# A change to a kernel

A Trainium2 kernel in Tile for eight cores. Each change is traced through the code before it is run; then its result is given, and at the end why.

## The inputs

From the reference program:

~~~python
D_MODEL = 2048
BATCH = 1
SEQ = 512
DEPTH = 1
P_DIM = 256
CHUNK = 64
MIX_WIDTH = D_MODEL
MLSTM_WIDTH = MIX_WIDTH // 2
MLSTM_HEADS = 8
MLSTM_HEAD_DIM = MLSTM_WIDTH // MLSTM_HEADS
QK_CONV = 4
POOL_WIDTH = MIX_WIDTH - MLSTM_WIDTH
POOL_WINDOWS = (2, 4, 8, 16)
POOL_GROUPS = len(POOL_WINDOWS)
POOL_GROUP_WIDTH = POOL_WIDTH // POOL_GROUPS
D_FF = 4 * D_MODEL
IN_COLS = 4 * MLSTM_WIDTH + 2 * MLSTM_HEADS + POOL_WIDTH
SPLITS = [MLSTM_WIDTH, 2 * MLSTM_WIDTH, 3 * MLSTM_WIDTH, 4 * MLSTM_WIDTH,
          4 * MLSTM_WIDTH + MLSTM_HEADS, 4 * MLSTM_WIDTH + 2 * MLSTM_HEADS]
EPS = 1e-6
kernel_name = "hybrid_mlstm_pool_stream_block"
_drawn_inputs = setup_float32
def setup_float32(seed: int = 0) -> dict:
    key = jax.random.key(0)
    ks = jax.random.split(key, 24)
    H = MLSTM_HEADS
    nrm = lambda k, shape, s: jax.random.normal(k, shape, jnp.float32) * s
    gain = lambda k, shape: 1.0 + 0.05 * jax.random.normal(k, shape, jnp.float32)
    f_bias = jnp.linspace(3.0, 6.0, H, dtype=jnp.float32)
    b_gates = jnp.concatenate([
        nrm(ks[3], (DEPTH, H), 0.1),
        f_bias[None, :] + nrm(ks[4], (DEPTH, H), 0.1)], axis=-1)
    return {
        "x": nrm(ks[0], (BATCH, SEQ, D_MODEL), 1.0),
        "p": nrm(ks[1], (DEPTH, BATCH, SEQ, P_DIM), 1.0),
        "w_in": nrm(ks[2], (DEPTH, D_MODEL, IN_COLS), D_MODEL ** -0.5),
        "b_gates": b_gates,
        "w_qk_conv": nrm(ks[5], (DEPTH, QK_CONV, 2 * MLSTM_WIDTH), QK_CONV ** -0.5),
        "g_mlstm": gain(ks[6], (DEPTH, MLSTM_WIDTH)),
        "w_pool": nrm(ks[7], (DEPTH, POOL_GROUPS, POOL_GROUP_WIDTH, POOL_GROUP_WIDTH), POOL_GROUP_WIDTH ** -0.5),
        "pool_scale": gain(ks[8], (DEPTH, POOL_WIDTH)),
        "w_out": nrm(ks[9], (DEPTH, MIX_WIDTH, D_MODEL), MIX_WIDTH ** -0.5),
        "g_mix_pre": gain(ks[10], (DEPTH, D_MODEL)),
        "g_mix_post": gain(ks[11], (DEPTH, D_MODEL)),
        "w_ff1": nrm(ks[12], (DEPTH, D_MODEL, D_FF), D_MODEL ** -0.5),
        "w_ff2": nrm(ks[13], (DEPTH, D_FF, D_MODEL), D_FF ** -0.5),
        "g_ff_pre": gain(ks[14], (DEPTH, D_MODEL)),
        "g_ff_post": gain(ks[15], (DEPTH, D_MODEL)),
        "w_ple_proj": nrm(ks[16], (DEPTH, P_DIM, D_MODEL), P_DIM ** -0.5),
        "w_ple_gate": nrm(ks[17], (DEPTH, D_MODEL, D_MODEL), D_MODEL ** -0.5),
        "g_ple_gate": gain(ks[18], (DEPTH, D_MODEL)),
        "g_ple_post": gain(ks[19], (DEPTH, D_MODEL)),
    }
def setup_float32(seed=0):
    import zlib
    import numpy as np
    out = dict(_drawn_inputs(seed))
    spreads = {}
    factors = {'g_mlstm': 3.085, 'g_ple_gate': 5.804}
    for name, (base, spread) in spreads.items():
        noise = np.random.default_rng([zlib.crc32(name.encode()), seed]).standard_normal(out[name].shape)
        drawn = base * np.exp(spread * noise) if base else spread * noise
        out[name] = __import__('jax').numpy.asarray(drawn.astype(out[name].dtype))
    for name, factor in factors.items():
        out[name] = (out[name] * factor).astype(out[name].dtype)
    return out
def setup_inputs():
    return {k: jnp.asarray(v).astype(jnp.bfloat16) for k, v in setup_float32(0).items()}
~~~

## The kernel

This version passes the check below.

~~~python
import numpy as np
import ml_dtypes
import concourse.bass as bass
import concourse.tile as tile
from concourse import mybir
BF = mybir.dt.bfloat16
F32 = mybir.dt.float32
ACT = mybir.ActivationFunctionType
ALU = mybir.AluOpType
ALL8 = ("core_a", "core_b", "hbm")
EPS = 1e-6
D = 2048
GRP = [list(range(8))]
WINDOWS = (2, 4, 8, 16)
def input_shard_spec():
    return {
        "w_ff1": (None, None, ALL8),
        "w_ff2": (None, ALL8, None),
    }
def const_f32():
    i = np.arange(128)
    ident = np.eye(128, dtype=np.float32)
    tri = np.concatenate([(i[:, None] <= i[None, :]).astype(np.float32), np.ones((128, 128), np.float32)], 1)
    grp = ((i[:, None] % 32) == (i[None, :] % 32)).astype(np.float32) / D
    return np.concatenate([ident, tri, grp], 1)
def const_bf():
    i = np.arange(128)
    ident = np.eye(128, dtype=np.float32)
    mask = np.where(i[:, None] <= i[None, :], 0.0, -1e30).astype(np.float32)
    j = np.arange(32)
    sel = [((j[None, :] // 16 == t) & (j[None, :] % 16 == i[:, None] % 16)).astype(np.float32) for t in range(2)]
    return np.concatenate([ident, mask] + sel, 1).astype(ml_dtypes.bfloat16)
def pool_table():
    i = np.arange(128)
    tabs = []
    for c in range(8):
        w = WINDOWS[c // 2]
        d = i[None, :] - i[:, None]
        band = ((d >= 0) & (d < w)).astype(np.float64)
        eye = np.eye(128)
        first = band / np.minimum(i + 1, w)[None, :] - eye
        diag = band / w - eye
        off = ((d + 128 >= 0) & (d + 128 < w)).astype(np.float64) / w
        tabs.append(np.concatenate([first, diag, off], 1))
    return np.concatenate(tabs, 0).astype(ml_dtypes.bfloat16)
def kernel(tc, ins, outs):
    nc = tc.nc
    out = outs[0]
    pid = nc.partition_id()
    PE, V, S, G, SP = nc.tensor, nc.vector, nc.scalar, nc.gpsimd, nc.sync
    cf_d = nc.inline_tensor(const_f32(), name="cf_tab")
    cb_d = nc.inline_tensor(const_bf(), name="cb_tab")
    pt_d = nc.inline_tensor(pool_table(), name="pool_tab")
    x2 = ins["x"][0]
    p2 = ins["p"][0, 0]
    w_in = ins["w_in"][0].rearrange("(kt p) c -> p kt c", p=128)
    w_out = ins["w_out"][0]
    w_ff1 = ins["w_ff1"][0].rearrange("(kt p) c -> p kt c", p=128)
    w_ff2 = ins["w_ff2"][0].rearrange("(kt p) c -> p kt c", p=128)
    w_gate = ins["w_ple_gate"][0].rearrange("(kt p) c -> p kt c", p=128)
    w_pp = ins["w_ple_proj"][0].rearrange("(kt p) c -> p kt c", p=128)
    S.preload_act_table_set("natural_log_exp_and_others")
    with (
        tc.sbuf_pool(name="fix", bufs=1) as fix,
        tc.sbuf_pool(name="reg", bufs=1) as reg,
        tc.sbuf_pool(name="wrk", bufs=2) as wrk,
        tc.sbuf_pool(name="snd", bufs=3) as sndp,
        tc.psum_pool(name="mm", bufs=4) as mmp,
        tc.psum_pool(name="tp", bufs=2) as tpp,
        tc.psum_pool(name="sm", bufs=2) as smp,
    ):
        def mm(name):
            return mmp.tile([128, 512], F32, name=name, tag="mm")
        def sm(shape, name):
            return smp.tile(shape, F32, name=name, tag="sm")
        KB = 1024
        xt = [reg.tile([128, D], BF, name=f"x{i}", offset=4 * KB * i) for i in range(4)]
        xnT = [reg.tile([128, 16, 256], BF, name=f"xnT{h}", offset=16 * KB + 8 * KB * h) for h in range(2)]
        wqk = reg.tile([128, 16, 256], BF, name="wqk", offset=32 * KB)
        wnat = reg.tile([128, 16, 400], BF, name="wnat", offset=40 * KB)
        junk = reg.tile([128, D], BF, name="junk", offset=40 * KB + 12800)
        FT0 = 40 * KB + 12800 + 4096
        wpp = reg.tile([128, 2, D], BF, name="wpp", offset=FT0)
        WO0 = FT0 + 8 * KB
        wop = reg.tile([128, 2, D], BF, name="wop", offset=WO0)
        F10 = WO0 + 8 * KB
        wf1 = reg.tile([128, 16, 1024], BF, name="wf1", offset=F10)
        cf = fix.tile([128, 512], F32, name="cf")
        cb = fix.tile([128, 320], BF, name="cb")
        rows = fix.tile([64, 128], BF, name="rows")
        bg = fix.tile([128, 16], BF, name="bg")
        gml = fix.tile([128, 128], BF, name="gml")
        ptab = fix.tile([128, 3, 128], BF, name="ptab")
        wpl = fix.tile([128, 256], BF, name="wpl")
        woh = fix.tile([128, D], BF, name="woh")
        xo = [fix.tile([128, 512], BF, name=f"xo{h}") for h in range(2)]
        po = [fix.tile([32, 256], BF, name=f"po{h}") for h in range(2)]
        gbc = {g: fix.tile([128, 512], BF, name="bc_" + g) for g in ("g_mix_post", "g_ff_post", "g_ple_post")}
        V.memset(rows[:], 0.0)
        for lt in range(2):
            SP.dma_start(out=xt[lt][:], in_=x2[128 * lt:128 * lt + 128, :])
        S.dma_start(out=cb[:], in_=cb_d[:, :])
        S.dma_start(out=rows[0:16, :], in_=ins["g_mix_pre"][0].rearrange("(r c) -> r c", c=128))
        S.dma_start(out=rows[16:32, :], in_=ins["g_ff_pre"][0].rearrange("(r c) -> r c", c=128))
        S.dma_start(out=rows[32:48, :], in_=ins["g_ple_gate"][0].rearrange("(r c) -> r c", c=128))
        for j in range(2):
            SP.dma_start(out=wqk[:, :, 128 * j:128 * j + 128], in_=w_in[:, :, bass.ds(pid * 128 + 1024 * j, 128)])
        G.dma_start(out=rows[48:52, :], in_=ins["w_qk_conv"][0][:, bass.ds(pid * 128, 128)])
        G.dma_start(out=rows[52:56, :], in_=ins["w_qk_conv"][0][:, bass.ds(pid * 128 + 1024, 128)])
        G.dma_start(
            out=rows[56:58, :],
            in_=ins["pool_scale"][0].rearrange("(r c) -> r c", c=128)[bass.ds((pid // 2) * 2, 2), :],
        )
        G.dma_start(out=cf[:], in_=cf_d[:, :])
        G.dma_start(out=bg[:], in_=ins["b_gates"][0:1, :].to_broadcast([128, 16]))
        G.dma_start(out=gml[:], in_=ins["g_mlstm"][0:1, bass.ds(pid * 128, 128)].to_broadcast([128, 128]))
        G.dma_start(out=ptab[:], in_=pt_d[bass.ds(pid * 128, 128), :].rearrange("p (a b) -> p a b", a=3))
        G.dma_start(out=wpl[:], in_=ins["w_pool"][0].rearrange("g c d -> (g c) d")[bass.ds(pid * 128, 128), :])
        for lt in range(2, 4):
            SP.dma_start(out=xt[lt][:], in_=x2[128 * lt:128 * lt + 128, :])
        SP.dma_start(out=wnat[:, :, 0:128], in_=w_in[:, :, bass.ds(pid * 128 + 2048, 128)])
        SP.dma_start(out=wnat[:, :, 128:144], in_=w_in[:, :, 4096:4112])
        SP.dma_start(out=wnat[:, :, 144:272], in_=w_in[:, :, bass.ds(pid * 128 + 4112, 128)])
        SP.dma_start(out=wnat[:, :, 272:400], in_=w_in[:, :, bass.ds(pid * 128 + 3072, 128)])
        SP.dma_start(out=wop[:], in_=w_out[bass.ds((pid // 2) * 256 + 1024, 256), :].rearrange("(k p) c -> p k c", p=128))
        SP.dma_start(out=woh[:], in_=w_out[bass.ds(pid * 128, 128), :])
        for h in range(2):
            for n in range(4):
                SP.dma_start(out=xo[h][32 * n:32 * n + 32, :], in_=x2[bass.ds(pid * 32 + 256 * h, 32), 512 * n:512 * n + 512])
            SP.dma_start(out=po[h][:], in_=p2[bass.ds(pid * 32 + 256 * h, 32), :])
        for gname in gbc:
            for n in range(4):
                SP.dma_start(out=gbc[gname][32 * n:32 * n + 32, :], in_=ins[gname][0:1, 512 * n:512 * n + 512].to_broadcast([32, 512]))
        SP.dma_start(out=wpp[:], in_=w_pp)
        for q in range(4):
            SP.dma_start(out=wf1[:, 4 * q:4 * q + 4, :], in_=w_ff1[:, 4 * q:4 * q + 4, :])
        identb, maskb = cb[:, 0:128], cb[:, 128:256]
        sel = [cb[:, 256:288], cb[:, 288:320]]
        identf, trif, grpf = cf[:, 0:128], cf[:, 128:384], cf[:, 384:512]
        onesq = fix.tile([128, 128], F32, name="onesq")
        V.memset(onesq[:], 1.0)
        epst = fix.tile([128, 1], F32, name="epst")
        V.memset(epst[:], EPS)
        gT = fix.tile([128, 64], F32, name="gT")
        gps = tpp.tile([128, 64], BF, name="gps", tag="tp")
        PE.transpose(gps[:], rows[:], cb[0:64, 0:64])
        V.tensor_copy(gT[:], gps[:])
        def rsqrt_col(dst, src, scale):
            S.activation(dst, src, ACT.Ln, bias=epst[:], scale=scale)
            S.activation(dst, dst, ACT.Exp, scale=-0.5)
        xrs = fix.tile([128, 4, 2], F32, name="xrs")
        RB = [wrk.tile([128, 256], F32, name=f"RB{h}", tag="rl") for h in range(2)]
        def x_tr(lt):
            h, l2 = lt // 2, lt % 2
            for b in range(2):
                tp = tpp.tile([128, 8, 128], BF, name="xtp", tag="tp")
                for k in range(8):
                    PE.transpose(tp[:, k, :], xt[lt][:, (8 * b + k) * 128:(8 * b + k) * 128 + 128], identb)
                V.tensor_tensor(
                    xnT[h][:, 8 * b:8 * b + 8, l2 * 128:l2 * 128 + 128], tp[:],
                    gT[:, 8 * b:8 * b + 8].unsqueeze(2).to_broadcast([128, 8, 128]), ALU.mult)
        def x_stat(lt):
            S.activation(junk[:], xt[lt][:], ACT.Square, accum_out=xrs[:, lt, 0:1])
            rsqrt_col(xrs[:, lt, 0:1], xrs[:, lt, 0:1], 1.0 / D)
            V.tensor_scalar(xrs[:, lt, 1:2], xrs[:, lt, 0:1], -1.0, None, ALU.mult)
        def x_bcast(h):
            ps = sm([128, 256], "rbp")
            for l2 in range(2):
                dg = wrk.tile([128, 128], F32, name="dg", bufs=1)
                V.tensor_scalar(dg[:], identf, xrs[:, 2 * h + l2, 0:1], None, ALU.mult)
                PE.matmul(ps[:, 128 * l2:128 * l2 + 128], lhsT=onesq[:], rhs=dg[:], start=True, stop=True)
            S.activation(RB[h][:], ps[:], ACT.Copy)
        qkr = fix.tile([128, 2, 3 + 512], F32, name="qkr")
        V.memset(qkr[:, :, 0:3], 0.0)
        qkT = fix.tile([128, 2, 512], BF, name="qkT")
        v1 = fix.tile([128, 4, 129], BF, name="v1")
        V.memset(v1[:, :, 128:129], 1.0)
        un = fix.tile([128, 4, 128], BF, name="un")
        acol = fix.tile([128, 4], F32, name="acol")
        carry = fix.tile([1, 2], F32, name="carry")
        Wp = fix.tile([128, D], BF, name="Wp")
        r1 = [fix.tile([128, 4, 2, 512], BF, name=f"rcv{h}") for h in range(2)]
        hna = [fix.tile([128, 8, 512], BF, name=f"hna{h}") for h in range(2)]
        def sigmoid_inplace(t):
            V.tensor_scalar(t, t, 1e18, 1.0, ALU.min, ALU.add)
            S.activation(t, t, ACT.Ln)
            S.activation(t, t, ACT.Exp, scale=-1.0)
        go = [wrk.tile([128, 2, 128], F32, name=f"go{h}", bufs=1) for h in range(2)]
        gcol = [wrk.tile([128, 2, 2], F32, name=f"gcol{h}", bufs=1) for h in range(2)]
        def qk_proj(h):
            c0 = 256 * h
            qk = mm("qk")
            for j in range(2):
                for kt in range(16):
                    PE.matmul(qk[:, 256 * j:256 * j + 256], lhsT=wqk[:, kt, 128 * j:128 * j + 128], rhs=xnT[h][:, kt, :],
                              start=(kt == 0), stop=(kt == 15))
            V.tensor_tensor(qkr[:, :, 3 + c0:3 + c0 + 256], qk[:].rearrange("p (j t) -> p j t", j=2),
                            RB[h][:].unsqueeze(1).to_broadcast([128, 2, 256]), ALU.mult)
            z = wrk.tile([128, 2, 256], F32, name="z", bufs=1)
            for j in range(2):
                w0 = 48 + 4 * j
                V.tensor_scalar(z[:, j, :], qkr[:, j, c0 + 3:c0 + 259], gT[:, w0 + 3:w0 + 4], None, ALU.mult)
                for k in range(3):
                    V.scalar_tensor_tensor(z[:, j, :], qkr[:, j, c0 + k:c0 + k + 256], gT[:, w0 + k:w0 + k + 1], z[:, j, :], ALU.mult, ALU.add)
            sg = wrk.tile([128, 2, 256], F32, name="sg", bufs=1)
            S.activation(sg[:], z[:], ACT.Exp, scale=-1.0)
            sigmoid_inplace(sg[:])
            V.tensor_tensor(qkT[:, :, c0:c0 + 256], z[:], sg[:], ALU.mult)
        def vg_proj(lt):
            h, l2 = lt // 2, lt % 2
            pn = mm("pn")
            for kt in range(16):
                PE.matmul(pn[:, 0:144], lhsT=xnT[h][:, kt, 128 * l2:128 * l2 + 128], rhs=wnat[:, kt, 0:144],
                          start=(kt == 0), stop=(kt == 15))
            gt = wrk.tile([128, 16], F32, name="gt")
            V.scalar_tensor_tensor(gt[:], pn[:, 128:144], xrs[:, lt, 0:1], bg[:], ALU.mult, ALU.add)
            V.tensor_copy(gcol[h][:, l2, 0:1], gt[:, bass.ds(pid, 1)])
            V.tensor_copy(gcol[h][:, l2, 1:2], gt[:, bass.ds(pid + 8, 1)])
            S.activation(v1[:, lt, 0:128], pn[:, 0:128], ACT.Copy, scale=xrs[:, lt, 0:1])
        def uo_proj(lt):
            h, l2 = lt // 2, lt % 2
            pn = mm("pn")
            for kt in range(16):
                PE.matmul(pn[:, 0:256], lhsT=xnT[h][:, kt, 128 * l2:128 * l2 + 128], rhs=wnat[:, kt, 144:400],
                          start=(kt == 0), stop=(kt == 15))
            V.tensor_scalar(un[:, lt, :], pn[:, 0:128], xrs[:, lt, 0:1], None, ALU.mult)
            g = go[h][:, l2, :]
            S.activation(g, pn[:, 128:256], ACT.Exp, scale=xrs[:, lt, 1:2])
            sigmoid_inplace(g)
            V.tensor_tensor(g, g, gml[:], ALU.mult)
        hT = [fix.tile([128, 2, 8, 16], BF, name=f"hT{h}") for h in range(2)]
        pT = [fix.tile([128, 2, 8, 16], BF, name=f"pT{h}") for h in range(2)]
        def perm_dst(t, l2):
            return t[:, :, 4 * l2:4 * l2 + 4, :].rearrange("p t s i -> p s t i")
        Mbs, Pts, nms, expms, hhs = [None] * 2, [None] * 2, [None] * 4, [None] * 2, [None] * 4
        def gate_rows(h):
            ax = wrk.tile([128, 2], F32, name="ax")
            lf = wrk.tile([128, 2], F32, name="lf")
            S.activation(ax[:], gcol[h][:, :, 1], ACT.Abs)
            S.activation(ax[:], ax[:], ACT.Exp, scale=-1.0)
            S.activation(ax[:], ax[:], ACT.Ln, bias=1.0)
            V.scalar_tensor_tensor(lf[:], gcol[h][:, :, 1], 0.0, ax[:], ALU.min, ALU.subtract)
            rp = sm([1, 512], "rp")
            PE.matmul(rp[:, 0:256], lhsT=lf[:, 0:1], rhs=trif[:, 0:256], start=True, stop=False)
            PE.matmul(rp[:, 128:256], lhsT=lf[:, 1:2], rhs=trif[:, 0:128], start=False, stop=True)
            for l2 in range(2):
                PE.matmul(rp[:, 256 + 128 * l2:384 + 128 * l2], lhsT=gcol[h][:, l2, 0:1], rhs=identf, start=True, stop=True)
            brow = wrk.tile([1, 256], F32, name="brow", bufs=1)
            Mrow = wrk.tile([1, 256], F32, name="Mrow", bufs=1)
            V.tensor_scalar(brow[:], rp[:, 0:256], 0.0 if h == 0 else carry[:, 0:1], None, ALU.add)
            ar = wrk.tile([1, 256], F32, name="ar", bufs=1)
            V.tensor_tensor(ar[:], rp[:, 256:512], brow[:], ALU.subtract)
            V.tensor_tensor_scan(Mrow[:], ar[:], ar[:], 0.0 if h == 0 else carry[:, 1:2], ALU.max, ALU.max)
            nM = wrk.tile([1, 256], F32, name="nM", bufs=1)
            V.tensor_scalar(nM[:], Mrow[:], -1.0, None, ALU.mult)
            bm = wrk.tile([1, 256], F32, name="bm", bufs=1)
            V.tensor_tensor(bm[:], brow[:], Mrow[:], ALU.add)
            if h == 0:
                V.tensor_copy(carry[:, 0:1], brow[:, 255:256])
                V.tensor_copy(carry[:, 1:2], Mrow[:, 255:256])
            return ar, nM, bm
        def gate_cols(h, ar, nM, bm):
            cp = sm([128, 4], "cp")
            for l2 in range(2):
                PE.matmul(cp[:, l2:l2 + 1], lhsT=ar[:, 128 * l2:128 * l2 + 128], rhs=onesq[0:1, 0:1], start=True, stop=True)
                PE.matmul(cp[:, 2 + l2:3 + l2], lhsT=bm[:, 128 * l2:128 * l2 + 128], rhs=onesq[0:1, 0:1], start=True, stop=True)
            V.tensor_copy(acol[:, 2 * h:2 * h + 2], cp[:, 0:2])
            expms[h] = wrk.tile([128, 2], F32, name="expm")
            S.activation(expms[h][:], cp[:, 2:4], ACT.Exp, scale=-1.0)
            Mb = mm("Mb")
            PE.matmul(Mb[:, 0:256], lhsT=onesq[0:1, :], rhs=nM[:], start=True, stop=True)
            PE.matmul(Mb[:, 256:512], lhsT=onesq[0:1, :], rhs=nM[:], start=True, stop=False)
            PE.matmul(Mb[:, 256:512].rearrange("p (a b) -> p a b", a=2), lhsT=identb,
                      rhs=maskb.unsqueeze(1).to_broadcast([128, 2, 128]), start=False, stop=True)
            Mbs[h] = Mb
        def scores(h):
            c0, Mb = 256 * h, Mbs[h]
            Pts[h] = []
            for jt in range(2 * h + 2):
                W = wrk.tile([128, 256], F32, name="W")
                sp = mm("sp")
                P = wrk.tile([128, 256], BF, name=f"P{jt}", bufs=1)
                lo = 0
                if jt < 2 * h:
                    S.activation(W[:], Mb[:, 0:256], ACT.Exp, bias=acol[:, jt:jt + 1])
                elif jt == 2 * h:
                    S.activation(W[:, 0:128], Mb[:, 256:384], ACT.Exp, bias=acol[:, jt:jt + 1])
                    S.activation(W[:, 128:256], Mb[:, 128:256], ACT.Exp, bias=acol[:, jt:jt + 1])
                else:
                    lo = 128
                    S.activation(W[:, 128:256], Mb[:, 384:512], ACT.Exp, bias=acol[:, jt:jt + 1])
                PE.matmul(sp[:, lo:256], lhsT=qkT[:, 1, 128 * jt:128 * jt + 128], rhs=qkT[:, 0, c0 + lo:c0 + 256], start=True, stop=True)
                V.scalar_tensor_tensor(P[:, lo:256], sp[:, lo:256], 128.0 ** -0.5, W[:, lo:256], ALU.mult, ALU.mult)
                Pts[h].append(P)
        def numer(lt):
            h, l2 = lt // 2, lt % 2
            nm = mm("nm")
            for jt in range(lt + 1):
                PE.matmul(nm[:, 0:129], lhsT=Pts[h][jt][:, 128 * l2:128 * l2 + 128], rhs=v1[:, jt, :], start=(jt == 0), stop=(jt == lt))
            dn = wrk.tile([128, 1], F32, name="dn")
            V.scalar_tensor_tensor(dn[:], nm[:, 128:129], -1.0, expms[h][:, l2:l2 + 1], ALU.mult, ALU.max)
            V.tensor_tensor(dn[:], nm[:, 128:129], dn[:], ALU.max)
            V.reciprocal(dn[:], dn[:])
            ss = wrk.tile([128, 1], F32, name="hss")
            jk = wrk.tile([128, 128], BF, name="jk")
            S.activation(jk[:], nm[:, 0:128], ACT.Square, scale=dn[:], accum_out=ss[:])
            rsqrt_col(ss[:], ss[:], 1.0 / 128)
            V.tensor_tensor(ss[:], ss[:], dn[:], ALU.mult)
            hh = wrk.tile([128, 128], BF, name="hh")
            V.scalar_tensor_tensor(hh[:], nm[:, 0:128], ss[:], go[h][:, l2, :], ALU.mult, ALU.mult)
            hhs[lt] = hh
        def h_tr(lt):
            h, l2 = lt // 2, lt % 2
            tp = tpp.tile([128, 128], BF, name="htp", tag="tp")
            PE.transpose(tp[:], hhs[lt][:], identb)
            V.tensor_copy(perm_dst(hT[h], l2), tp[:].rearrange("p (s t i) -> p s t i", s=4, t=2))
        def pooling(lt):
            h, l2 = lt // 2, lt % 2
            pp = mm("pp")
            PE.matmul(pp[:, 0:128], lhsT=un[:, lt, :], rhs=ptab[:, 0 if lt == 0 else 1, :], start=True, stop=(lt == 0))
            if lt > 0:
                PE.matmul(pp[:, 0:128], lhsT=un[:, lt - 1, :], rhs=ptab[:, 2, :], start=False, stop=True)
            S.activation(perm_dst(pT[h], l2), pp[:, 0:128].rearrange("p (s t i) -> p s t i", s=4, t=2), ACT.Copy)
        def make_wp():
            tp = tpp.tile([128, 2, 128], BF, name="wtp", tag="tp")
            wT = wrk.tile([128, 2, 128], BF, name="wT")
            for k in range(2):
                PE.transpose(tp[:, k, :], wpl[:, 128 * k:128 * k + 128], identb)
                V.tensor_scalar(wT[:, k, :], tp[:, k, :], gT[:, 56 + k:57 + k], None, ALU.mult)
            for n in range(4):
                ps = mm("wps")
                for k in range(2):
                    PE.matmul(ps[:], lhsT=wT[:, k, :], rhs=wop[:, k, 512 * n:512 * n + 512], start=(k == 0), stop=(k == 1))
                S.activation(Wp[:, 512 * n:512 * n + 512], ps[:], ACT.Copy)
        def exchange(h, produce, stream, between=None):
            between = between or {}
            with tc.collective(replica_groups=GRP, shared_outs=[r1[h][:]], sems=1, stream=stream) as cc:
                (sem,) = cc.sems
                total = 0
                for n in range(4):
                    snd = sndp.tile([128, 2, 512], BF, name="snd")
                    for t in range(2):
                        ps = mm("ps")
                        produce(n, t, ps)
                        if t == 0:
                            S.activation(snd[:, t, :], ps[:], ACT.Copy)
                        else:
                            V.tensor_copy(snd[:, t, :], ps[:])
                        if t == 1:
                            total += cc.remote_dma_broadcast_einops(
                                r1[h][:, n, :, :], snd[:], remote_sem=sem,
                                rearrange="R (S i) t f -> S (R i) t f", sizes={"i": 16})
                        if 2 * n + t in between:
                            between[2 * n + t]()
                cc.wait_inc(sem, total, acquire=[r1[h][:]])
        def gather(h, mine, stream):
            with tc.collective(replica_groups=GRP, shared_outs=[hna[h][:]], sems=1, stream=stream) as cc:
                (sem,) = cc.sems
                inc = cc.remote_dma_broadcast_einops(hna[h][:], mine, remote_sem=sem, repeat="R p f -> S p R f")
                cc.wait_inc(sem, inc, acquire=[hna[h][:]])
        def row_ms(src):
            jk = wrk.tile([128, 512], BF, name="rj", bufs=1)
            ss = wrk.tile([128, 1], F32, name="rss")
            S.activation(jk[:], src, ACT.Square, accum_out=ss[:])
            ps = sm([128, 1], "rps")
            PE.matmul(ps[:], lhsT=grpf, rhs=ss[:], start=True, stop=True)
            return ps
        hres = [fix.tile([128, 512], BF, name=f"hres{h}") for h in range(2)]
        hbf = [fix.tile([128, 512], BF, name=f"hbf{h}") for h in range(2)]
        st = [fix.tile([128, 8], F32, name=f"st{h}") for h in range(2)]
        def post_sum(h, gpost, mid=None):
            ps = mm("sum")
            for t in range(2):
                for n in range(4):
                    PE.matmul(ps[32 * n:32 * n + 32, :], lhsT=sel[t], rhs=r1[h][:, n, t, :], start=(t == 0), stop=(t == 1),
                              tile_position=(0, 32 * n))
            if mid:
                mid()
            ms = row_ms(ps[:])
            tmp = wrk.tile([128, 512], F32, name="tmp", tag="z", bufs=1)
            V.tensor_tensor(tmp[:], ps[:], gpost[:], ALU.mult)
            return tmp, ms
        def post_res(h, tmp, ms, resid, deferred):
            c = st[h]
            if deferred:
                S.activation(c[:, 3:4], ms[:], ACT.Ln, bias=epst[:], scale=c[:, 1:2])
                S.activation(c[:, 4:5], c[:, 3:4], ACT.Exp, scale=-0.5, bias=c[:, 2:3])
            else:
                rsqrt_col(c[:, 4:5], ms[:], 1.0)
            V.scalar_tensor_tensor(hbf[h][:], tmp[:], c[:, 4:5], resid, ALU.mult, ALU.add)
            V.scalar_tensor_tensor(hres[h][:], tmp[:], c[:, 4:5], resid, ALU.mult, ALU.add)
        def ff_stat(h):
            c, ms = st[h], row_ms(hres[h][:])
            S.activation(c[:, 0:1], ms[:], ACT.Ln, bias=epst[:], scale=1.0)
            S.activation(c[:, 1:2], c[:, 0:1], ACT.Exp, scale=-2.0)
            V.tensor_scalar(c[:, 2:3], c[:, 0:1], -1.0, None, ALU.mult)
        def gate_stat(h):
            c, ms = st[h], row_ms(hres[h][:])
            rsqrt_col(c[:, 5:6], ms[:], 1.0)
            V.tensor_scalar(c[:, 6:7], c[:, 5:6], -1.0, None, ALU.mult)
        def pre_tr(h, gcol0):
            tp = tpp.tile([128, 4, 4, 32], BF, name="hntp", tag="tp")
            for kk in range(4):
                PE.transpose(tp[:, kk, :, :].rearrange("p n t -> p (n t)"), hbf[h][:, 128 * kk:128 * kk + 128], identb)
            hn = wrk.tile([128, 4, 4, 32], BF, name="hn")
            V.tensor_tensor(hn[:], tp[:], gT[:, gcol0:gcol0 + 16].rearrange("p (n k) -> p k n", n=4).unsqueeze(3).to_broadcast([128, 4, 4, 32]), ALU.mult)
            return hn
        es = [fix.tile([128, 512], F32, name=f"es{h}") for h in range(2)]
        def make_e(h):
            tp = tpp.tile([128, 2, 32], BF, name="ptp", tag="tp")
            for k in range(2):
                PE.transpose(tp[:, k, :], po[h][:, 128 * k:128 * k + 128], cb[0:32, 0:32])
            pTt = wrk.tile([128, 2, 32], BF, name="pTt")
            V.tensor_copy(pTt[:], tp[:])
            ps = mm("eps")
            for k in range(2):
                for n in range(4):
                    PE.matmul(ps[32 * n:32 * n + 32, :], lhsT=pTt[:, k, :], rhs=wpp[:, k, 512 * n:512 * n + 512],
                              start=(k == 0), stop=(k == 1), tile_position=(0, 32 * n))
            V.tensor_copy(es[h][:], ps[:])
        def out_proj(h, between=None):
            def produce(n, t, ps):
                PE.matmul(ps[:], lhsT=hT[h][:, t, :, :].rearrange("p s i -> p (s i)"), rhs=woh[:, 512 * n:512 * n + 512], start=True, stop=False)
                PE.matmul(ps[:], lhsT=pT[h][:, t, :, :].rearrange("p s i -> p (s i)"), rhs=Wp[:, 512 * n:512 * n + 512], start=False, stop=True)
            exchange(h, produce, f"s{h}", between)
        ffT = [reg.tile([128, 8, 2, 8, 16], BF, name=f"ffT{h}", offset=FT0 + 4 * KB * h) for h in range(2)]
        wf2 = [reg.tile([128, D], BF, name=f"wf2_{k}", offset=4 * KB * k) for k in range(8)]
        wg = []
        for kt in range(16):
            off = 32 * KB + 4 * KB * kt if kt < 6 else WO0 + 4 * KB * (kt - 6) if kt < 8 else F10 + 4 * KB * (kt - 8)
            wg.append(reg.tile([128, D], BF, name=f"wg{kt}", offset=off))
        def load_gate(lo, hi):
            for kt in range(lo, hi):
                SP.dma_start(out=wg[kt][:], in_=w_gate[:, kt, :])
        def ff1(h, ht):
            hv = hna[h][:].rearrange("p R (k n t) -> p R k n t", k=4, n=4)
            ps = mm("f1")
            for kt in range(16):
                PE.matmul(ps[:, 0:256].rearrange("p (R t) -> p R t", R=8), lhsT=wf1[:, kt, 128 * ht:128 * ht + 128],
                          rhs=hv[:, :, kt % 4, kt // 4, :], start=(kt == 0), stop=(kt == 15))
            rl = wrk.tile([128, 256], F32, name="rl")
            S.activation(rl[:], ps[:, 0:256], ACT.Relu)
            rv = rl[:].rearrange("p (s t i) -> p s t i", s=8, t=2)
            V.tensor_tensor(ffT[h][:, ht, :, :, :].rearrange("p t s i -> p s t i"), rv, rv, ALU.mult)
        def ff2(h, between=None):
            def produce(n, t, ps):
                for ht in range(8):
                    PE.matmul(ps[:], lhsT=ffT[h][:, ht, t, :, :].rearrange("p s i -> p (s i)"), rhs=wf2[ht][:, 512 * n:512 * n + 512],
                              start=(ht == 0), stop=(ht == 7))
            exchange(h, produce, f"s{h}", between)
        def gate_mm(hn, ps, lo, hi):
            for kt in range(lo, hi):
                for n in range(4):
                    PE.matmul(ps[32 * n:32 * n + 32, :], lhsT=hn[:, kt % 4, kt // 4, :], rhs=wg[kt][:, 512 * n:512 * n + 512],
                              start=(kt == 0), stop=(kt == 15), tile_position=(0, 32 * n))
        def finish(h, ps):
            sg = wrk.tile([128, 512], F32, name="gsg", tag="sg", bufs=1)
            S.activation(sg[:], ps[:], ACT.Exp, scale=st[h][:, 6:7])
            sigmoid_inplace(sg[:])
            V.tensor_tensor(sg[:], sg[:], es[h][:], ALU.mult)
            ms = row_ms(sg[:])
            V.tensor_tensor(sg[:], sg[:], gbc["g_ple_post"][:], ALU.mult)
            c = st[h][:, 7:8]
            rsqrt_col(c, ms[:], 1.0)
            ob = wrk.tile([128, 512], BF, name="ob", bufs=1)
            V.scalar_tensor_tensor(ob[:], sg[:], c, hres[h][:], ALU.mult, ALU.add)
            gather(h, ob[:], f"s{h}")
            for n in range(4):
                SP.dma_start(
                    out=out[0, 256 * h:256 * h + 256, 512 * n:512 * n + 512].rearrange("(R t) f -> t R f", R=8),
                    in_=hna[h][32 * n:32 * n + 32, :, :])
        sched = tc.manual_schedule(engines={mybir.EngineType.PE})
        sched.__enter__()
        x_tr(0)
        x_stat(0)
        x_tr(1)
        x_stat(1)
        x_bcast(0)
        qk_proj(0)
        x_tr(2)
        x_tr(3)
        x_stat(2)
        x_stat(3)
        vg_proj(0)
        vg_proj(1)
        rowsA = gate_rows(0)
        x_bcast(1)
        uo_proj(0)
        gate_cols(0, *rowsA)
        uo_proj(1)
        scores(0)
        qk_proj(1)
        numer(0)
        numer(1)
        vg_proj(2)
        vg_proj(3)
        pooling(0)
        pooling(1)
        make_wp()
        h_tr(0)
        h_tr(1)
        rowsB = gate_rows(1)
        out_proj(0)
        gate_cols(1, *rowsB)
        uo_proj(2)
        scores(1)
        uo_proj(3)
        for k in range(8):
            SP.dma_start(out=wf2[k][:], in_=w_ff2[:, k, :])
        load_gate(0, 8)
        numer(2)
        numer(3)
        pooling(2)
        pooling(3)
        make_e(0)
        make_e(1)
        A = post_sum(0, gbc["g_mix_post"])
        h_tr(2)
        h_tr(3)
        post_res(0, *A, xo[0][:], False)
        hn = pre_tr(0, 16)
        gather(0, hn[:].rearrange("p k n t -> p (k n t)"), "s0")
        out_proj(1)
        ff_stat(0)
        for ht in range(8):
            if ht == 2:
                A = post_sum(1, gbc["g_mix_post"])
            if ht == 3:
                post_res(1, *A, xo[1][:], False)
                hn = pre_tr(1, 16)
                gather(1, hn[:].rearrange("p k n t -> p (k n t)"), "s1")
            if ht == 5:
                ff_stat(1)
            ff1(0, ht)
        for ht in range(8):
            ff1(1, ht)
        load_gate(8, 16)
        ff2(0)
        keep = {}
        def b0():
            keep["A"] = post_sum(0, gbc["g_ff_post"])
        def b1():
            post_res(0, *keep["A"], hres[0][:], True)
            keep["hn"] = pre_tr(0, 32)
        def b2():
            gate_stat(0)
        ff2(1, {2: b0, 3: b1, 4: b2})
        gA, gB = mm("gate"), mm("gate")
        gate_mm(keep["hn"], gA, 0, 8)
        A = post_sum(1, gbc["g_ff_post"], lambda: gate_mm(keep["hn"], gA, 8, 11))
        gate_mm(keep["hn"], gA, 11, 16)
        post_res(1, *A, hres[1][:], True)
        hn = pre_tr(1, 32)
        gate_mm(hn, gB, 0, 4)
        gate_stat(1)
        gate_mm(hn, gB, 4, 16)
        finish(0, gA)
        finish(1, gB)
        sched.__exit__(None, None, None)
~~~

## The check

Each version is built for the chip and then run in the instruction-level simulator with its race detector on. The run must end, and the outputs must be finite and agree with the reference within bounds. A version can fail by a data race, a semaphore race, a deadlock, NaN or inf, wrong values, a read of memory that it has not written, or a refusal by the build. The simulator fills memory that was never written with NaN and refuses most reads of bytes that still belong to an earlier tile. Tile gives a tile its slot at its first write; tiles of one tag take their slots in the order in which the code first writes them, while other ready work may be reordered; a deadlock over slots is found when the kernel is built.

## Change 1, to the kernel above

~~~diff
--- before.py
+++ after.py
@@ -87,7 +87,8 @@
         wf1 = reg.tile([128, 16, 1024], BF, name="wf1", offset=F10)
         cf = fix.tile([128, 512], F32, name="cf")
         cb = fix.tile([128, 320], BF, name="cb")
-        rows = fix.tile([64, 128], BF, name="rows")
+        rows = fix.tile([48, 128], BF, name="rows")
+        rows2 = fix.tile([16, 128], BF, name="rows2")
         bg = fix.tile([128, 16], BF, name="bg")
         gml = fix.tile([128, 128], BF, name="gml")
         ptab = fix.tile([128, 3, 128], BF, name="ptab")
@@ -96,41 +97,39 @@
         xo = [fix.tile([128, 512], BF, name=f"xo{h}") for h in range(2)]
         po = [fix.tile([32, 256], BF, name=f"po{h}") for h in range(2)]
         gbc = {g: fix.tile([128, 512], BF, name="bc_" + g) for g in ("g_mix_post", "g_ff_post", "g_ple_post")}
-        V.memset(rows[:], 0.0)
-        for lt in range(2):
+        V.memset(rows2[:], 0.0)
+        for lt in range(4):
             SP.dma_start(out=xt[lt][:], in_=x2[128 * lt:128 * lt + 128, :])
         S.dma_start(out=cb[:], in_=cb_d[:, :])
         S.dma_start(out=rows[0:16, :], in_=ins["g_mix_pre"][0].rearrange("(r c) -> r c", c=128))
         S.dma_start(out=rows[16:32, :], in_=ins["g_ff_pre"][0].rearrange("(r c) -> r c", c=128))
         S.dma_start(out=rows[32:48, :], in_=ins["g_ple_gate"][0].rearrange("(r c) -> r c", c=128))
+        G.dma_start(out=cf[:], in_=cf_d[:, :])
         for j in range(2):
             SP.dma_start(out=wqk[:, :, 128 * j:128 * j + 128], in_=w_in[:, :, bass.ds(pid * 128 + 1024 * j, 128)])
-        G.dma_start(out=rows[48:52, :], in_=ins["w_qk_conv"][0][:, bass.ds(pid * 128, 128)])
-        G.dma_start(out=rows[52:56, :], in_=ins["w_qk_conv"][0][:, bass.ds(pid * 128 + 1024, 128)])
+        G.dma_start(out=rows2[0:4, :], in_=ins["w_qk_conv"][0][:, bass.ds(pid * 128, 128)])
+        G.dma_start(out=rows2[4:8, :], in_=ins["w_qk_conv"][0][:, bass.ds(pid * 128 + 1024, 128)])
         G.dma_start(
-            out=rows[56:58, :],
+            out=rows2[8:10, :],
             in_=ins["pool_scale"][0].rearrange("(r c) -> r c", c=128)[bass.ds((pid // 2) * 2, 2), :],
         )
-        G.dma_start(out=cf[:], in_=cf_d[:, :])
         G.dma_start(out=bg[:], in_=ins["b_gates"][0:1, :].to_broadcast([128, 16]))
         G.dma_start(out=gml[:], in_=ins["g_mlstm"][0:1, bass.ds(pid * 128, 128)].to_broadcast([128, 128]))
         G.dma_start(out=ptab[:], in_=pt_d[bass.ds(pid * 128, 128), :].rearrange("p (a b) -> p a b", a=3))
         G.dma_start(out=wpl[:], in_=ins["w_pool"][0].rearrange("g c d -> (g c) d")[bass.ds(pid * 128, 128), :])
-        for lt in range(2, 4):
-            SP.dma_start(out=xt[lt][:], in_=x2[128 * lt:128 * lt + 128, :])
+        for h in range(2):
+            for n in range(4):
+                G.dma_start(out=xo[h][32 * n:32 * n + 32, :], in_=x2[bass.ds(pid * 32 + 256 * h, 32), 512 * n:512 * n + 512])
+            G.dma_start(out=po[h][:], in_=p2[bass.ds(pid * 32 + 256 * h, 32), :])
+        for gname in gbc:
+            for n in range(4):
+                G.dma_start(out=gbc[gname][32 * n:32 * n + 32, :], in_=ins[gname][0:1, 512 * n:512 * n + 512].to_broadcast([32, 512]))
         SP.dma_start(out=wnat[:, :, 0:128], in_=w_in[:, :, bass.ds(pid * 128 + 2048, 128)])
         SP.dma_start(out=wnat[:, :, 128:144], in_=w_in[:, :, 4096:4112])
         SP.dma_start(out=wnat[:, :, 144:272], in_=w_in[:, :, bass.ds(pid * 128 + 4112, 128)])
         SP.dma_start(out=wnat[:, :, 272:400], in_=w_in[:, :, bass.ds(pid * 128 + 3072, 128)])
         SP.dma_start(out=wop[:], in_=w_out[bass.ds((pid // 2) * 256 + 1024, 256), :].rearrange("(k p) c -> p k c", p=128))
         SP.dma_start(out=woh[:], in_=w_out[bass.ds(pid * 128, 128), :])
-        for h in range(2):
-            for n in range(4):
-                SP.dma_start(out=xo[h][32 * n:32 * n + 32, :], in_=x2[bass.ds(pid * 32 + 256 * h, 32), 512 * n:512 * n + 512])
-            SP.dma_start(out=po[h][:], in_=p2[bass.ds(pid * 32 + 256 * h, 32), :])
-        for gname in gbc:
-            for n in range(4):
-                SP.dma_start(out=gbc[gname][32 * n:32 * n + 32, :], in_=ins[gname][0:1, 512 * n:512 * n + 512].to_broadcast([32, 512]))
         SP.dma_start(out=wpp[:], in_=w_pp)
         for q in range(4):
             SP.dma_start(out=wf1[:, 4 * q:4 * q + 4, :], in_=w_ff1[:, 4 * q:4 * q + 4, :])
@@ -141,10 +140,16 @@
         V.memset(onesq[:], 1.0)
         epst = fix.tile([128, 1], F32, name="epst")
         V.memset(epst[:], EPS)
-        gT = fix.tile([128, 64], F32, name="gT")
-        gps = tpp.tile([128, 64], BF, name="gps", tag="tp")
-        PE.transpose(gps[:], rows[:], cb[0:64, 0:64])
-        V.tensor_copy(gT[:], gps[:])
+        gT = fix.tile([128, 48], F32, name="gT")
+        gT2 = fix.tile([128, 16], F32, name="gT2")
+        def cols1():
+            gps = tpp.tile([128, 48], BF, name="gps", tag="tp")
+            PE.transpose(gps[:], rows[:], cb[0:48, 0:48])
+            V.tensor_copy(gT[:], gps[:])
+        def cols2():
+            gps = tpp.tile([128, 16], BF, name="gps2", tag="tp")
+            PE.transpose(gps[:], rows2[:], cb[0:16, 0:16])
+            V.tensor_copy(gT2[:], gps[:])
         def rsqrt_col(dst, src, scale):
             S.activation(dst, src, ACT.Ln, bias=epst[:], scale=scale)
             S.activation(dst, dst, ACT.Exp, scale=-0.5)
@@ -187,21 +192,20 @@
             S.activation(t, t, ACT.Exp, scale=-1.0)
         go = [wrk.tile([128, 2, 128], F32, name=f"go{h}", bufs=1) for h in range(2)]
         gcol = [wrk.tile([128, 2, 2], F32, name=f"gcol{h}", bufs=1) for h in range(2)]
-        def qk_proj(h):
+        def qk_mm(h, j, qk):
+            for kt in range(16):
+                PE.matmul(qk[:, 256 * j:256 * j + 256], lhsT=wqk[:, kt, 128 * j:128 * j + 128], rhs=xnT[h][:, kt, :],
+                          start=(kt == 0), stop=(kt == 15))
+        def qk_post(h, qk):
             c0 = 256 * h
-            qk = mm("qk")
-            for j in range(2):
-                for kt in range(16):
-                    PE.matmul(qk[:, 256 * j:256 * j + 256], lhsT=wqk[:, kt, 128 * j:128 * j + 128], rhs=xnT[h][:, kt, :],
-                              start=(kt == 0), stop=(kt == 15))
             V.tensor_tensor(qkr[:, :, 3 + c0:3 + c0 + 256], qk[:].rearrange("p (j t) -> p j t", j=2),
                             RB[h][:].unsqueeze(1).to_broadcast([128, 2, 256]), ALU.mult)
             z = wrk.tile([128, 2, 256], F32, name="z", bufs=1)
             for j in range(2):
-                w0 = 48 + 4 * j
-                V.tensor_scalar(z[:, j, :], qkr[:, j, c0 + 3:c0 + 259], gT[:, w0 + 3:w0 + 4], None, ALU.mult)
+                w0 = 4 * j
+                V.tensor_scalar(z[:, j, :], qkr[:, j, c0 + 3:c0 + 259], gT2[:, w0 + 3:w0 + 4], None, ALU.mult)
                 for k in range(3):
-                    V.scalar_tensor_tensor(z[:, j, :], qkr[:, j, c0 + k:c0 + k + 256], gT[:, w0 + k:w0 + k + 1], z[:, j, :], ALU.mult, ALU.add)
+                    V.scalar_tensor_tensor(z[:, j, :], qkr[:, j, c0 + k:c0 + k + 256], gT2[:, w0 + k:w0 + k + 1], z[:, j, :], ALU.mult, ALU.add)
             sg = wrk.tile([128, 2, 256], F32, name="sg", bufs=1)
             S.activation(sg[:], z[:], ACT.Exp, scale=-1.0)
             sigmoid_inplace(sg[:])
@@ -326,7 +330,7 @@
             wT = wrk.tile([128, 2, 128], BF, name="wT")
             for k in range(2):
                 PE.transpose(tp[:, k, :], wpl[:, 128 * k:128 * k + 128], identb)
-                V.tensor_scalar(wT[:, k, :], tp[:, k, :], gT[:, 56 + k:57 + k], None, ALU.mult)
+                V.tensor_scalar(wT[:, k, :], tp[:, k, :], gT2[:, 8 + k:9 + k], None, ALU.mult)
             for n in range(4):
                 ps = mm("wps")
                 for k in range(2):
@@ -429,9 +433,10 @@
         for kt in range(16):
             off = 32 * KB + 4 * KB * kt if kt < 6 else WO0 + 4 * KB * (kt - 6) if kt < 8 else F10 + 4 * KB * (kt - 8)
             wg.append(reg.tile([128, D], BF, name=f"wg{kt}", offset=off))
-        def load_gate(lo, hi):
-            for kt in range(lo, hi):
-                SP.dma_start(out=wg[kt][:], in_=w_gate[:, kt, :])
+        loads = [(wf2[k], w_ff2[:, k, :]) for k in range(8)] + [(wg[k], w_gate[:, k, :]) for k in range(16)]
+        def load_next():
+            dst, src = loads.pop(0)
+            S.dma_start(out=dst[:], in_=src)
         def ff1(h, ht):
             hv = hna[h][:].rearrange("p R (k n t) -> p R k n t", k=4, n=4)
             ps = mm("f1")
@@ -440,6 +445,7 @@
                           rhs=hv[:, :, kt % 4, kt // 4, :], start=(kt == 0), stop=(kt == 15))
             rl = wrk.tile([128, 256], F32, name="rl")
             S.activation(rl[:], ps[:, 0:256], ACT.Relu)
+            load_next()
             rv = rl[:].rearrange("p (s t i) -> p s t i", s=8, t=2)
             V.tensor_tensor(ffT[h][:, ht, :, :, :].rearrange("p t s i -> p s t i"), rv, rv, ALU.mult)
         def ff2(h, between=None):
@@ -469,51 +475,51 @@
                 SP.dma_start(
                     out=out[0, 256 * h:256 * h + 256, 512 * n:512 * n + 512].rearrange("(R t) f -> t R f", R=8),
                     in_=hna[h][32 * n:32 * n + 32, :, :])
-        sched = tc.manual_schedule(engines={mybir.EngineType.PE})
+        PEO = mybir.EngineType.PE
+        ACO = mybir.EngineType.Activation
+        sched = tc.manual_schedule(engines={PEO})
         sched.__enter__()
-        x_tr(0)
-        x_stat(0)
-        x_tr(1)
-        x_stat(1)
+        cols1()
+        for lt in range(4):
+            x_tr(lt)
+            x_stat(lt)
         x_bcast(0)
-        qk_proj(0)
-        x_tr(2)
-        x_tr(3)
-        x_stat(2)
-        x_stat(3)
+        cols2()
+        qk0 = mm("qk")
+        qk_mm(0, 0, qk0)
+        qk_mm(0, 1, qk0)
+        qk_post(0, qk0)
+        x_bcast(1)
         vg_proj(0)
         vg_proj(1)
+        qk1 = mm("qk")
+        qk_mm(1, 0, qk1)
         rowsA = gate_rows(0)
-        x_bcast(1)
-        uo_proj(0)
+        qk_mm(1, 1, qk1)
         gate_cols(0, *rowsA)
-        uo_proj(1)
+        vg_proj(2)
         scores(0)
-        qk_proj(1)
+        qk_post(1, qk1)
+        vg_proj(3)
         numer(0)
         numer(1)
-        vg_proj(2)
-        vg_proj(3)
+        uo_proj(0)
+        uo_proj(1)
+        rowsB = gate_rows(1)
+        h_tr(0)
         pooling(0)
+        make_wp()
         pooling(1)
-        make_wp()
-        h_tr(0)
         h_tr(1)
-        rowsB = gate_rows(1)
         out_proj(0)
         gate_cols(1, *rowsB)
         uo_proj(2)
         scores(1)
         uo_proj(3)
-        for k in range(8):
-            SP.dma_start(out=wf2[k][:], in_=w_ff2[:, k, :])
-        load_gate(0, 8)
         numer(2)
         numer(3)
         pooling(2)
         pooling(3)
-        make_e(0)
-        make_e(1)
         A = post_sum(0, gbc["g_mix_post"])
         h_tr(2)
         h_tr(3)
@@ -521,6 +527,11 @@
         hn = pre_tr(0, 16)
         gather(0, hn[:].rearrange("p k n t -> p (k n t)"), "s0")
         out_proj(1)
+        make_e(0)
+        make_e(1)
+        sched.__exit__(None, None, None)
+        sched = tc.manual_schedule(engines={PEO, ACO})
+        sched.__enter__()
         ff_stat(0)
         for ht in range(8):
             if ht == 2:
@@ -534,8 +545,7 @@
             ff1(0, ht)
         for ht in range(8):
             ff1(1, ht)
-        load_gate(8, 16)
-        ff2(0)
+        ff2(0, {k: load_next for k in range(8)})
         keep = {}
         def b0():
             keep["A"] = post_sum(0, gbc["g_ff_post"])
~~~

### Trace

1. The diff, hunk by hunk.
 - `rows` shrinks to 48 rows; `rows2 [16,128]` is new, in pool `fix`.
 - The memset moves to `rows2`. All four x loads run first on `SP`; the loads of `cf`, `xo`, `po` and `gbc` run on `G`.
 - `gT` becomes 48 columns, `gT2` 16; `cols1` and `cols2` use PSUM tag `tp`.
 - `qk_proj` is split into `qk_mm` and `qk_post`; the conv taps come from `gT2[:, 0:8]`.
 - `make_wp` reads `gT2[:, 8:10]`.
 - `load_gate` becomes a list `loads`, popped by `load_next` on `S`, called from each `ff1` and from the `between` of `ff2(0)`.
 - The schedule is reordered: `x_tr`, `x_bcast`, `vg_proj`, `uo_proj`, `numer`, `h_tr`, `pooling` and `make_e` move; the second part also holds the ScalarE order by hand.

2. Row tables. `rows[0:16]`, `[16:32]` and `[32:48]` are each filled by one DMA, so all 48 rows are written. `rows2` gets rows 0:4, 4:8 and 8:10, and the memset covers 10:16. The transposes use `cb[0:48, 0:48]` and `cb[0:16, 0:16]`, corners of the identity that match the operands' 48 and 16 partitions. The outputs are BF tiles of 48 and 16 columns, each even, so the two-element words of a 2-byte transpose stay whole. Old column 48 + 4j + k becomes 4j + k, and old 56 + k becomes 8 + k. `cols1` precedes `x_tr(0)`, and `cols2` precedes `qk_post` and `make_wp`. The remaining readers of `gT` use 0:16, 16:32 and 32:48. This closes.

3. Loads moved to `G`. They are plain copies from DRAM to SBUF, legal on that queue, and have the same slices and dtypes as before. `cf` is written under the same name before its readers in the code, so dependencies follow. Growth in `fix` is `rows2` alone, 256 bytes per partition, with `gT` and `gT2` together at the old 64 columns before padding. Small.

4. PSUM tag `mm`, four slots. Could holding `qk1` across other tiles lock up? First writes in order: `qk0`, pn(0), pn(1), `qk1`, `Mb`(0), pn(2), sp, sp, pn(3), nm, nm. `qk0` is freed by `qk_post(0)`, and `Mb` can take its slot. While `qk1` and `Mb` are held, two slots rotate over pn(2), sp0 and sp1; each is freed by VectorE or ScalarE work that needs nothing later in the list. `qk_post(1)` then frees `qk1`. Its inputs `RB[1]` (from `x_bcast(1)`) and `gT2` are already made. No slot cycle.

5. Group flags in `qk1`. `qk_mm(1, 0, qk1)` and `qk_mm(1, 1, qk1)` share one 2 KiB bank in columns 0:256 and 256:512. Group 0 closes with `stop=(kt == 15)` before group 1 opens. The Trainium skill states that a `first_mm` clears the bank's written-bits and not the data, so group 0's sums survive. `gate_rows(0)` between them writes `rp`, another tile. This closes.

6. The gates. `gate_rows(0)` needs `gcol[0]` from `vg_proj(0)` and `vg_proj(1)`, both earlier. `gate_rows(1)` needs `gcol[1]` from `vg_proj(2)` and `vg_proj(3)`, both earlier, plus `carry` from `gate_rows(0)`. `scores(0)` needs `acol`, `Mbs[0]` and `qkT[:, :, 0:256]`, all produced by then. This closes.

7. `numer` against `uo_proj`. The new order reads:
 `vg_proj(3)`, `numer(0)`, `numer(1)`, `uo_proj(0)`, `uo_proj(1)`.
 The old order had `uo_proj(0)` and `uo_proj(1)` before `scores(0)`. Who writes the output gate before `numer(0)` reads it? The read is
 `V.scalar_tensor_tensor(hh[:], nm[:, 0:128], ss[:], go[h][:, l2, :], ALU.mult, ALU.mult)`
 with h = 0 and l2 = 0, so it touches `go[0][:, 0, :]`. The only writers of `go` are in `uo_proj`: `S.activation(g, pn[:, 128:256], ACT.Exp, scale=xrs[:, lt, 1:2])`, then `sigmoid_inplace(g)` and the multiply by `gml`. `go` is declared by `wrk.tile([128, 2, 128], F32, name=f"go{h}", bufs=1)`, and no memset touches it.
 Trip lt = 0: no writer of `go[0]` has been traced. Trip lt = 1: `go[0][:, 1, :]` is read, again with no writer traced. Only then do `uo_proj(0)` and `uo_proj(1)` write it.

8. Can reordering rescue the read? Tile derives dependencies from the order of accesses in the code. The later write is a write after a read, so it must follow `numer(0)`, never precede it. PE order is held by hand too: the matmuls of `nm` for lt = 0 and 1 are issued before those of `uo_proj(0)`. Hence every schedule reads `go[0]` ahead of its data. The tile has no slot yet either, since a slot comes with the first write. The read is of a tile that nothing has written.

9. Second half: lt = 2 and 3. `uo_proj(2)` and `uo_proj(3)` stand before `numer(2)` and `numer(3)`, so `go[1]` is written in time. `pooling(0)` and `pooling(1)` follow `uo_proj(0)` and `uo_proj(1)`, so `un` is present. `pooling(2)` and `pooling(3)` also follow their writers. The fault touches the first half only.

10. The streamed loads. 16 calls of `ff1` and 8 slots in `ff2(0)`'s `between` give 24 pops, and the list holds 8 + 16 = 24. `ff1(0, 0..7)` loads `wf2[0..7]`, at 0 to 32 KiB over `xt` and `xnT`, whose last readers `uo_proj(2)` and `uo_proj(3)` are earlier. `ff1(1, 0..7)` loads `wg[0..7]`: `wg[0..5]` ends at 56 KiB, below `FT0` at 57856 bytes, and `wg[6..7]` lies over `wop`, read last by `make_wp`. `ff2(0)` loads `wg[8..15]` over `wf1` after the last `ff1`. Does the ScalarE queue block itself? The waits are on earlier work, and any ScalarE work that it needs is placed ahead of the load. No cycle. All eight `wf2` tiles are written before `ff2(0)` and all `wg` before `gate_mm`.

11. `make_e` now follows `out_proj(1)`. `wpp` lies under `ffT[0]` and `ffT[1]`, first written by `ff1`, which is traced after both `make_e` calls. `es` is read only in `finish`. This closes.

12. Weighing. The splits, loads and slots hold. The read of `go[0]` in `numer(0)` and `numer(1)` precedes its only writers on every schedule and is met before the exchanges. The forecast is a read of never-written memory. A rejection while the slot is being placed (build or deadlock), or NaN in the product, are the less likely names for the same fault.

Verdict before the run: it reads memory that it has not written, or goes out of bounds (chance of passing: 3 in 100).

### Result

The version read memory that it had not written, or went out of bounds.

~~~text
concourse.bass_interp.WorkerFailure: Worker process crashed during simulation: 1 (exit code 1), 2 (exit code 1), 3 (exit code 1), 4 (exit code 1), 5 (exit code 1), 6 (exit code 1), 7 (exit code 1), 8 (exit code 1)
Worker 1 raised RuntimeError: Attempt to read data for sbuf tensor go0_225 (id: 52) accessed memory that's uninitialized
(The other workers' errors are in this exception's `raised`, and on stderr.)
~~~

## Trying a fix

Steps 7 and 8 found this fault: `go0_225` in worker 1's message is the tile `go[0]`, read by `numer(0)` before either of its writers. Both `uo_proj(0)` and `uo_proj(1)` must precede `numer(0)`; the rest of the new order can stay.

~~~diff
--- before.py
+++ after.py
@@ -502,8 +502,8 @@
         qk_post(1, qk1)
         vg_proj(3)
+        uo_proj(0)
+        uo_proj(1)
         numer(0)
         numer(1)
-        uo_proj(0)
-        uo_proj(1)
         rowsB = gate_rows(1)
         h_tr(0)
~~~

Each half of `go[0]` now has its writer before `numer` reads it, and `un` is still ready for `pooling`. In tag `mm` the two `pn` tiles come before the two `nm` tiles; `Mb` and `qk1` are freed earlier, so four slots suffice. No tile is added. The remaining risk is a fault hidden behind the early crash, in the ScalarE loads over old tiles or the hand-held ScalarE order; the tracing of both closes. Chance of passing: 90 in 100.

The patched version passed the check.

The patched version passes, so the order cures the fault in the simulator; it was not run on a chip. "Both `uo_proj(0)` and `uo_proj(1)` must precede `numer(0)`" asks too much: `numer(0)` reads only `go[0][:, 0, :]`, which `uo_proj(0)` writes, and `uo_proj(1)` need only precede `numer(1)`. The patch gives up the early place of the `numer` calls in the TensorE order. The rest of the change stays.

## Why change 1 failed

Tile takes dependencies from the order in which the code makes the accesses, so a write placed later can only wait for the read. Before the change, `uo_proj(0)` and `uo_proj(1)` stood ahead of `scores(0)`, and so ahead of both `numer` calls.

On a chip (not run) `hh` would be scaled by whatever bytes lay at that address, so the first half's outputs would be wrong. That follows from the code, not only from the checker's rule.

The trace in hindsight. The forecast was right. Step 7 decided it by listing the writers of `go` against the new call order, and step 8 showed that the scheduler cannot turn a later write into an earlier one. The failing run stopped at this read, so it did not test the later parts. The patched version leaves the split projections, the slot order of `mm` up to `scores(0)` and the streamed loads of steps 4, 5 and 10 as they were, and its pass supports those closings in the simulator. The aside in step 12 about a build rejection or NaN is settled against both. Step 10 is wrong in one detail that does not change its closing: `uo_proj(2)` and `uo_proj(3)` read `xnT[1]` only, while `xt` is read last in `x_tr` and `x_stat` and `xnT[0]` in `uo_proj(1)`, all ahead of the loads.

To carry over. When calls in a Tile kernel are reordered, list the reads that the moved calls make, and the reads by other calls of what the moved calls write. For each read, find the writer of the bytes that it takes earlier in the new order; a writer placed later in the code is ordered after the read, not before it.
